# A change to a kernel

A Trainium2 kernel in raw Bass. Each change is traced through the code before it is run; then its result is given, and at the end why.

## The inputs

From the reference program:

~~~python
D_MODEL = 1024
BATCH = 1
SEQ = 512
DEPTH = 2
HEAD_DIM = 64
NSA_HEADS = 8
NSA_KV_GROUPS = 1
NSA_HPG = NSA_HEADS // NSA_KV_GROUPS
SB_HEADS = 4
SB_HEAD_DIM = 128
ROPE_THETA = 500000.0
ROT_DIM = HEAD_DIM // 4
CMP_BLOCK = 32
CMP_STRIDE = 16
CMP_HIDDEN = 256
SEL_BLOCK = 64
SEL_TOP_N = 8
WINDOW = 512
Q_BLOCK = 128
D_FF = 4 * D_MODEL
RMS_EPS = 1e-6
NSA_W = NSA_HEADS * HEAD_DIM
KV_W = NSA_KV_GROUPS * HEAD_DIM
SB_W = SB_HEADS * SB_HEAD_DIM
IN_W = NSA_W + 6 * KV_W + 3 * NSA_HEADS + 3 * SB_W + 2 * D_MODEL
GRID_W = 64
CTX_LEN = 256
N_MIXERS = 2
D_FF_2 = 4 * D_MODEL
N_MOD = 6
NORM_EPS = 1e-6
MLA_HEADS = 8
MLA_NOPE = 128
MLA_ROPE = 64
MLA_V = 128
MLA_Q_RANK = 384
MLA_KV_RANK = 256
ROPE_BASE = 10000.0
GLA_HEADS = 4
GLA_DK = D_MODEL // 2 // GLA_HEADS
GLA_DV = D_MODEL // GLA_HEADS
GLA_GATE_RANK = 16
GLA_TAU = 16.0
GLA_CHUNK = 64
_drawn_inputs = setup_inputs
def setup_inputs(seed=0):
    out = dict(first_inputs(seed))
    for name, value in second_inputs(seed + 1).items():
        if name != "x":
            out[name + "_2"] = value
    return out
def setup_inputs(seed=0):
    import zlib
    import numpy as np
    out = dict(_drawn_inputs(seed))
    spreads = {}
    factors = {'ctx_2': 2.671,
     'norm_g_2': 5.792,
     'mla_g_q_2': 8.0,
     'mla_g_kv_2': 8.0,
     'gla_b_gate_2': 6.349,
     'gla_g_o_2': 8.0}
    for name, (base, spread) in spreads.items():
        noise = np.random.default_rng([zlib.crc32(name.encode()), seed]).standard_normal(out[name].shape)
        drawn = base * np.exp(spread * noise) if base else spread * noise
        out[name] = jnp.asarray(drawn.astype(out[name].dtype))
    for name, factor in factors.items():
        out[name] = (out[name] * factor).astype(out[name].dtype)
    return out
~~~

## The kernel

This version passes the check below. Parts that the changes do not touch are left out, as marked.

~~~python
from contextlib import ExitStack, contextmanager
import numpy as np
import concourse.bass as bass
from concourse import mybir
F32 = mybir.dt.float32
F32R = mybir.dt.float32r
I32 = mybir.dt.int32
U32 = mybir.dt.uint32
ALU = mybir.AluOpType
ACT = mybir.ActivationFunctionType
AX_X = mybir.AxisListType.X
P = 128
D = 1024
KT = D // P
SEQ = 512
CTX = 256
TOK = SEQ + CTX
# ... lines 18 to 21 left out
HD = 64
# ... lines 23 to 26 left out
NCP = 32
QT = SEQ // P
UNITS_QKV = 10
UNITS_CMP = 4
UNITS_MERGE = 12
UNITS_OUT = 4
FF_GROUPS = 8
UNITS_FF = 4 * FF_GROUPS
UNITS_1 = UNITS_QKV + UNITS_MERGE + UNITS_OUT + UNITS_FF
# ... lines 36 to 42 left out
CONSTS = ["ident", "negtri", "negones", "ones", "sbneg", "sb01", "causal", "cmpneg", "cmpvis",
# ... lines 44 to 79 left out
    tok = np.arange(SEQ)
# ... lines 81 to 90 left out
def load_unit(sp, k, n, src, width=UNIT, it=0, per=0):
# ... lines 92 to 94 left out
    sp.dma_start(k.raw[:, n % 2, 0:width], src).then_inc(k.w_loaded[n % 2], 16)
# ... lines 96 to 104 left out
def unit_ready(pe, k, n, it=0, per=0):
    pe.wait_ge(k.w_lo, n + 1 + per * it)
def mm3(pe, outs, whi, wlo, xs, start, stop):
    for c, (out, (xhi, xlo)) in enumerate(zip(outs, xs)):
        pe.matmul(out, whi, xhi, start=start, stop=False)
        pe.matmul(out, whi, xlo, start=False, stop=False)
    for out, (xhi, xlo) in zip(outs, xs):
# ... lines 112 to 118 left out
def dense_tile(pe, k, outs, w_tiles, x_hi, x_lo, tok, x_wait=None):
    for i, (whi, wlo) in enumerate(w_tiles):
        if x_wait is not None:
# ... lines 122 to 131 left out
class Norm:
    NAMES = ("squared", "summed", "root", "column", "inverse", "diag", "spread")
    def __init__(self, k, name, src, kt, tok, bank, it=0, sems=None):
        self.k, self.src, self.kt, self.tok, self.bank, self.it = k, src, kt, tok, bank, it
        self.nt = tok // P
        self.name = name
        self.sems = sems or [k.sem(f"{name}_{s}") for s in self.NAMES]
        self.squared, self.summed, self.root, self.column, self.inverse, self.diag, self.spread = self.sems
        self.sums = self.rb = k.ps[:, bank * 512:bank * 512 + tok]
        self.stat = k.ps[:, 3584:3584 + self.nt]
    def at(self, it):
        return Norm(self.k, self.name, self.src, self.kt, self.tok, self.bank, it, self.sems)
    def act_square(self, act, t):
        k, tok = self.k, self.tok
        if t >= 2:
# ... lines 147 to 162 stand in the diff
        for c0, w in chunks(self.tok):
            last = pe.matmul(self.sums[:, c0:c0 + w], k.c["ones"], k.sqt[:, t % 2, c0:c0 + w],
                             start=t == 0, stop=t == self.kt - 1)
        last.then_inc(self.summed, 1)
# ... lines 167 to 172 stand in the diff
                             start=True, stop=True)
        last.then_inc(self.column, 1)
        for j in range(self.nt):
            pe.wait_ge(self.diag, j + 1 + self.nt * self.it)
            last = pe.matmul(self.rb[:, j * P:(j + 1) * P], self.k.c["ones"], self.k.diag[:, j * P:(j + 1) * P],
# ... lines 178 to 188 left out
class Normed:
    def __init__(self, k, name, norm, hi, lo, parts):
        self.k, self.norm, self.hi, self.lo, self.parts = k, norm, hi, lo, parts
        self.scaled, self.hi_done, self.lo_done = [k.sem(f"{name}_{s}") for s in ("scaled", "hi_done", "lo_done")]
    def dve(self, dve):
        k, n = self.k, self.norm
        kt = n.kt
        np_ = len(self.parts)
        def lo(t):
            dve.wait_ge(self.hi_done, np_ * (t + 1))
            for c0, w, scale, shift in self.parts:
                src = k.sqt[:, t % 2, c0:c0 + w]
                hi = self.hi[:, t, c0:c0 + w].bitcast(F32)
                dst = self.lo[:, t, c0:c0 + w]
                if shift is None:
                    dve.tensor_tensor(dst, src, hi, ALU.subtract).then_inc(self.lo_done, 1)
# ... lines 205 to 217 left out
    def act(self, act):
        k, n = self.k, self.norm
        np_ = len(self.parts)
        for t in range(n.kt):
            act.wait_ge(self.scaled, np_ * (t + 1))
            for c0, w, scale, shift in self.parts:
                act.activation(self.hi[:, t, c0:c0 + w], k.sqt[:, t % 2, c0:c0 + w], ACT.Identity,
                               bias=0.0 if shift is None else shift[:, t:t + 1]).then_inc(self.hi_done, 1)
    def pe_wait(self, pe, t):
        pe.wait_ge(self.lo_done, len(self.parts) * (t + 1))
class Residual:
    def __init__(self, k, name, norm, x, parts):
        self.k, self.norm, self.x, self.parts = k, norm, x, parts
        self.scaled, self.even, self.odd = [k.sem(f"{name}_{s}") for s in ("scaled", "even", "odd")]
    def add(self, e, t, sem):
        n = self.norm
        e.wait_ge(self.scaled, len(self.parts) * (t + 1))
        e.tensor_tensor(self.x[:, t, 0:n.tok], self.x[:, t, 0:n.tok], n.src[:, t, 0:n.tok], ALU.add).then_inc(sem, 1)
# ... lines 236 to 264 left out
def stage_qkv(nc, k, b, stream, first_unit):
    norm = Norm(k, "n1", k.x, KT, SEQ, 5)
    normed = Normed(k, "h1", norm, k.hhi, k.hlo, [(0, SEQ, b.g[:, 0, :], None)])
# ... lines 268 to 276 stand in the diff
        def _(pe):
            norm.pe_all(pe)
# ... lines 279 to 281 left out
            for u in range(1, UNITS_QKV):
                n = n0 + u
                unit_ready(pe, k, n)
                if u < UNITS_QKV - 2:
                    for m in range(2):
                        if j >= ring:
                            pe.wait_ge(taken, j - ring + 1)
# ... lines 289 to 292 left out
                else:
                    for t in range(QT):
                        pe.wait_ge(taken, j - ring + 1)
# ... lines 296 to 301 left out
                        j += 1
        @block.vector
# ... lines 304 to 309 stand in the diff
        @block.scalar
        def _(act):
            norm.act_all(act)
            normed.act(act)
            j = 0
            def out(pairs, scale=1.0):
# ... lines 316 to 320 left out
                last.then_inc(taken, 1)
# ... lines 322 to 346 left out
def stage_rope(nc, k, b):
    turned, half1, half2, rotated = k.sem("rope_turned"), k.sem("rope_cos"), k.sem("rope_sin"), k.sem("rope_done")
    gated, flipped = k.sem("gate_sigmoid"), k.sem("value_flipped")
    srcs = [b.q[:, i, :] for i in range(4)] + [b.kk[:, i, :] for i in range(2)]
    dsts = [b.qr[:, i, :] for i in range(4)] + [b.kr[:, i, :] for i in range(2)]
    b.cw_loaded, b.small_loaded = [k.sem(f"cmp_w_loaded{u}") for u in range(4)], k.sem("cmp_small_loaded")
    with nc.Block() as block:
        @block.sync
        def _(sp):
            for u in range(2):
                sp.dma_start(b.cw[:, u, :], b.cw_src[u]).then_inc(b.cw_loaded[u], 16)
            for c in range(2):
                for r in range(2 if c == 0 else 1):
                    sp.dma_start(b.w2[:, c, :, 64 * r:64 * r + 64],
                                 b.w2_src[c].rearrange("(h p) n -> p h n", p=P)).then_inc(b.small_loaded, 16)
                sp.dma_start(b.pe[:, c, :], b.pe_src[c]).then_inc(b.small_loaded, 16)
            for u in range(2, 4):
                sp.dma_start(b.cw[:, u, :], b.cw_src[u]).then_inc(b.cw_loaded[u], 16)
        @block.tensor
        def _(pe):
            for i, src in enumerate(srcs):
                pe.matmul(k.ps[:, i * 512:(i + 1) * 512], k.c["rope_perm"], src, start=True, stop=True).then_inc(turned, 1)
            for t in range(QT):
                pe.transpose(k.ps[:, 3072 + t * P:3072 + (t + 1) * P], b.vv[:, t * P:(t + 1) * P], k.c["ident"]).then_inc(flipped, 1)
            pe.wait_ge(gated, 1)
            for t in range(QT):
                pe.transpose(k.ps[:, 3584 + t * 24:3584 + (t + 1) * 24], b.gate_t[0:24, t * P:(t + 1) * P],
                             k.c["ident"][0:24, 0:24]).then_inc(flipped, 1)
        @block.gpsimd
        def _(pool):
            for i, src in enumerate(srcs):
                if i >= 2:
                    pool.wait_ge(rotated, i - 1)
                pool.tensor_tensor(k.sqt[:, i % 2, 0:SEQ], src, b.cos, ALU.mult).then_inc(half1, 1)
        @block.vector
        def _(dve):
            for i, dst in enumerate(dsts):
                dve.wait_ge(turned, i + 1)
                if i:
                    dve.wait_ge(rotated, i)
                dve.tensor_tensor(k.acc[:, 0:SEQ], k.ps[:, i * 512:(i + 1) * 512], b.sin, ALU.mult).then_inc(half2, 1)
                dve.wait_ge(half2, i + 1)
                dve.wait_ge(half1, i + 1)
                dve.tensor_tensor(dst, k.acc[:, 0:SEQ], k.sqt[:, i % 2, 0:SEQ], ALU.add).then_inc(rotated, 1)
        @block.scalar
        def _(act):
            act.activation(b.gate_t[0:24, :], b.gate_t[0:24, :], ACT.Sigmoid).then_inc(gated, 1)
            act.wait_ge(flipped, QT)
            act.activation(b.v[:, :, :].rearrange("p a b -> p (a b)"), k.ps[:, 3072:3584], ACT.Copy)
            act.wait_ge(flipped, 2 * QT)
            act.activation(b.gate[:, :, :].rearrange("p a b -> p (a b)"), k.ps[:, 3584:3584 + 96], ACT.Copy)
def stage_compress(nc, k, b):
    added, hidden, gelu, turned, copied, outs_ready = (
        k.sem(f"cmp_{s}") for s in ("pe_added", "hidden", "gelu", "turned", "copied", "out"))
    half = CMP_T // 4
    with nc.Block() as block:
        @block.vector
        def _(dve):
            dve.wait_ge(b.small_loaded, 80)
            for c in range(2):
                view = b.kv_cmp[:, c, :].rearrange("p (c r) -> p r c", r=CMP_S)
                for h in range(2):
                    dve.tensor_tensor(b.blk[:, c, h * half:(h + 1) * half, 0:NC],
                                      view[:, 0:CMP_S:2, h:h + NC],
                                      b.pe[:, c, h * half:(h + 1) * half].unsqueeze(2).to_broadcast([P, half, NC]),
                                      ALU.add).then_inc(added, 1)
        @block.tensor
        def _(pe):
            def first_layer(c):
                for u in range(2):
                    pe.wait_ge(added, 2 * c + u + 1)
# ... lines 418 to 442 left out
        def _(act):
# ... lines 444 to 446 left out
            for c in range(2):
                act.wait_ge(turned, c + 1)
                src = k.ps[:, 1024 + 512 * c:1024 + 512 * c + 2 * NCP].rearrange("p (h c) -> p h c", c=NCP)
# ... lines 450 to 516 left out
def stage_causal_attention(nc, k, b, ada):
# ... lines 518 to 525 left out
    with nc.Block() as block:
# ... lines 527 to 658 left out
        def _(act):
            with act.Fori(0, HEADS // 2) as it:
                def exps(u):
# ... lines 662 to 665 left out
                    for br in range(2):
                        a = (u % 2) * 1024 + br * 512
                        last = act.activation(b.p[:, u % 2, br, 0:w], k.ps[:, a:a + w], ACT.Exp,
                                              bias=b.sst[:, u % 2, 1, br:br + 1], scale=HD ** -0.5,
# ... lines 670 to 699 left out
def stage_stick_breaking(nc, k, b):
# ... lines 701 to 706 left out
    with nc.Block() as block:
# ... lines 708 to 748 left out
        def _(pe):
            pe.wait_ge(s["staged"], 1)
            for j in order:
                pe.matmul(k.ps[:, j * 512:j * 512 + SEQ - j * P], b.kst[:, j * P:(j + 1) * P],
                          b.sbq[:, 0, j * P:SEQ], start=True, stop=True).then_inc(s["scored"], 1)
            with pe.Fori(0, SBH - 1) as it:
                head(pe, it, False)
            head(pe, SBH - 1, True)
# ... lines 757 to 779 left out
        def head_a(act, it, last_head):
# ... lines 781 to 789 left out
            for i, j in enumerate(order):
                sp = b.sp[:, j, j * P:SEQ]
                act.wait_ge(s["expd"], QT * it + i + 1)
                act.activation(sp, sp, ACT.Ln, bias=1.0).then_inc(s["logd"], 1)
            if not last_head:
                stage_keys(act, it + 1)
            act.wait_ge(s["summed"], it)
# ... lines 797 to 801 left out
        def _(act):
            stage_keys(act, 0)
            with act.Fori(0, SBH - 1) as it:
                head_a(act, it, False)
            head_a(act, SBH - 1, True)
def stage_merge(nc, k, b, stream, n0):
    names = ("ready", "taken_a", "taken_v", "gates", "part", "mixed", "hi_done", "lo_done")
    s = {n: k.sem(f"mg_{n}") for n in names}
    TURNS, PAIRS = 2, 2
    per = UNITS_MERGE // TURNS
    with nc.Block() as block:
        @block.sync
        def _(sp):
            with sp.Fori(0, TURNS) as it:
                for u in range(per):
                    load_unit(sp, k, n0 + u + 2, stream(n0 + u + 2 + per * it), it=it, per=per)
# ... lines 818 to 868 left out
        def _(dve):
            split_lo(dve, k, n0)
            split_lo(dve, k, n0 + 1)
            def turn(it, last_turn):
                for pr in range(PAIRS):
                    base = PAIRS * it + pr
                    for u in range(3):
                        if u == 2:
# ... lines 877 to 890 left out
                            for m in range(2):
                                dve.wait_ge(s["hi_done"], 2 * base + m + 1)
                                i = 4 * it + 2 * pr + m
                                dve.tensor_tensor(b.mlo[:, i, :], b.mt[:, m, :], b.mhi[:, i, :].bitcast(F32),
# ... lines 895 to 898 left out
                            split_lo(dve, k, n0 + 3 * pr + u + 2, it=it, per=per)
            with dve.Fori(0, TURNS - 1) as it:
# ... lines 901 to 907 stand in the diff
        @block.sync
        def _(sp):
            for n in range(n0 + 2, min(n0 + 4 + 2, last_unit)):
                load_unit(sp, k, n, stream(n))
        @block.tensor
        def _(pe):
            for j in range(KT):
                if j % 2 == 0:
                    unit_ready(pe, k, n0 + j // 2)
                if j >= ring:
                    pe.wait_ge(taken, j - ring + 1)
# ... lines 919 to 924 stand in the diff
                split_lo(dve, k, n0 + u)
        @block.scalar
# ... lines 927 to 943 stand in the diff
    ring = 4
    T1, T2 = 4, KT
    last_u = n0 + UNITS_FF
    with nc.Block() as block:
        @block.sync
        def _(sp):
            with sp.Fori(0, FF_GROUPS - 1) as it:
                for u in range(4):
                    load_unit(sp, k, n0 + u + 2, stream(n0 + u + 2 + 4 * it), it=it, per=4)
            for n in range(last_u - 2, min(last_u + 2, last_unit)):
                load_unit(sp, k, n, stream(n))
        @block.gpsimd
        def _(pool):
# ... lines 957 to 967 stand in the diff
                    if j in (0, 2, 4, 8):
                        unit_ready(pe, k, n, it, 4)
                    if j < T1:
                        if not first:
                            pe.wait_ge(s["added"], T2 * it - (T1 - 1 - j))
                    elif j < 2 * T1:
                        pe.wait_ge(s["relu"], T1 * it + (j - T1) + 1)
                    else:
                        pe.wait_ge(s["added"], T2 * it + j - 2 * T1 + 1)
                    _, outs = tile_out(k, j % ring, tok)
                    if j < T1:
                        last = dense_tile(pe, k, outs, unit_tiles(k, n, 0, KT, 256, j % 2), k.hhi, k.hlo, tok)
                    else:
# ... lines 981 to 992 stand in the diff
                def hidden_hi(j):
                    act.wait_ge(s["squared"], T1 * it + j + 1)
                    act.activation(hid_hi[:, j, 0:tok], k.sqt[:, j % 2, 0:tok], ACT.Copy).then_inc(s["hid_hi"], 1)
                for j in range(T1):
                    act.wait_ge(s["ready"], (T1 + T2) * it + j + 1)
                    base, _ = tile_out(k, j % ring, tok)
                    if j >= 2:
                        act.wait_ge(s["hid_lo"], T1 * it + j - 1)
                    act.activation(k.sqt[:, j % 2, 0:tok], k.ps[:, base:base + tok], ACT.Relu).then_inc(s["relu"], 1)
                    hidden_hi(j)
                    if j % 2:
                        split_hi(act, k, n0 + j // 2 + 2, (s["ready"], (T1 + T2) * it + j + 1), it=it, per=4)
                if not last_group:
                    split_hi(act, k, n0 + 4, (s["ready"], (T1 + T2) * it + 8), it=it, per=4)
                    split_hi(act, k, n0 + 5, (s["ready"], (T1 + T2) * it + 12), it=it, per=4)
# ... lines 1008 to 1013 stand in the diff
            n_post.dve_all(dve)
            res.dve(dve)
            n_pre.dve_all(dve)
            normed.dve(dve)
            def group(it, first, last_group):
                for j in range(T1):
                    dve.wait_ge(s["relu"], T1 * it + j + 1)
                    sq = k.sqt[:, j % 2, 0:tok]
                    dve.tensor_tensor(sq, sq, sq, ALU.mult).then_inc(s["squared"], 1)
                    dve.wait_ge(s["hid_hi"], T1 * it + j + 1)
                    dve.tensor_tensor(hid_lo[:, j, 0:tok], sq, hid_hi[:, j, 0:tok].bitcast(F32),
                                      ALU.subtract).then_inc(s["hid_lo"], 1)
                    if j % 2:
                        split_lo(dve, k, n0 + j // 2 + 2, it=it, per=4)
                for j in range(T2):
                    dve.wait_ge(s["ready"], (T1 + T2) * it + T1 + j + 1)
                    base, _ = tile_out(k, (T1 + j) % ring, tok)
                    src = k.ps[:, base:base + tok]
                    if first:
                        dve.tensor_copy(y[:, j, 0:tok], src).then_inc(s["added"], 1)
                    else:
                        dve.tensor_tensor(y[:, j, 0:tok], src, y[:, j, 0:tok], ALU.add).then_inc(s["added"], 1)
                    if j % 4 == 3 and not last_group:
                        split_lo(dve, k, n0 + 4 + j // 4, it=it, per=4)
            group(0, True, False)
            with dve.Fori(1, FF_GROUPS - 1) as it:
# ... lines 1040 to 1055 stand in the diff
            res.dve(dve)
# ... lines 1057 to 1064 stand in the diff
    c3 = float(np.float32(two_pi - c1 - c2))
    with nc.Block() as block:
        @block.sync
# ... lines 1068 to 1073 stand in the diff
            def link(ins):
                nonlocal n
# ... lines 1076 to 1082 left out
            for i, (dst, shift) in enumerate(((b.sin, 0.0), (b.cos, float(np.pi / 2)))):
# ... lines 1084 to 1087 left out
                link(dve.scalar_tensor_tensor(dst, turns, -c2, dst, ALU.mult, ALU.add))
                link(dve.scalar_tensor_tensor(dst, turns, -c3, dst, ALU.mult, ALU.add))
                link(dve.tensor_scalar(dst, dst, shift, None, ALU.add))
                link(dve.tensor_scalar(dst, dst, float(np.float32(np.pi)) , -float(np.float32(np.pi)), ALU.min, ALU.max))
            dve.sem_inc(sined, 1)
        @block.scalar
        def _(act):
# ... lines 1095 to 1100 stand in the diff
MLA_SCALE = float(192 ** -0.5)
def stage_modulation(nc, k, b, a, stream):
    loaded, biased, scales = k.sem("mod_loaded"), k.sem("mod_biased"), k.sem("mod_scales")
    with nc.Block() as block:
        @block.sync
        def _(sp):
            for dst, src in ((b.ada_b, a["ada_b"]), (b.g, a["norm_g2"]), (b.axial, a["axial"]), (b.g_q, a["g_q"]),
                             (b.g_kv, a["g_kv"]), (b.g_o, a["g_o"])):
                sp.dma_start(dst, src).then_inc(loaded, 16)
            load_unit(sp, k, 0, stream(0))
            load_unit(sp, k, 1, stream(1))
# ... lines 1112 to 1123 left out
def parts_of(b, layer, norm, tok, shift=None):
    out = []
    for v, (c0, w) in enumerate(((0, SEQ), (SEQ, CTX))):
        if c0 < tok:
            part = (c0, w, b.sc[:, 4 * layer + norm, :, v])
            out.append(part if shift is None else part + (b.mod[:, 6 * layer + shift, :, v],))
    return out
def stage_norm_dense(nc, k, name, stream, n0, n_units, width, cols, out, tok, parts):
    norm = Norm(k, f"{name}_n", k.x, KT, tok, 5)
    normed = Normed(k, f"{name}_h", norm, k.hhi, k.hlo, parts)
    ready, taken = k.sem(f"{name}_ready"), k.sem(f"{name}_taken")
    ring, per = 4, cols // P
    with nc.Block() as block:
        @block.sync
        def _(sp):
            for n in range(n0 + 2, n0 + n_units + 2):
                load_unit(sp, k, n, stream(n))
        @block.tensor
        def _(pe):
# ... lines 1143 to 1145 left out
            for j in range(per, n_units * per):
                if j % per == 0:
                    unit_ready(pe, k, n0 + j // per)
                if j >= ring:
                    pe.wait_ge(taken, j - ring + 1)
# ... lines 1151 to 1154 left out
        def _(dve):
            split_first(dve, k, n0, min(n_units, 2), width)
            norm.dve_all(dve)
            normed.dve(dve)
            for u in range(2, n_units):
                split_lo(dve, k, n0 + u, width)
        @block.scalar
        def _(act):
            norm.act_all(act)
            normed.act(act)
            for j in range(n_units * per):
                act.wait_ge(ready, j + 1)
                base, _ = tile_out(k, j % ring, tok)
                act.activation(out[:, j, 0:tok], k.ps[:, base:base + tok], ACT.Copy).then_inc(taken, 1)
                if j % per == per - 1 and j // per + 2 < n_units:
                    split_hi(act, k, n0 + j // per + 2, (ready, j + 1), width)
    return n0 + n_units
def stage_norm(nc, k, name, src, kt, hi, lo, scale):
    norm = Norm(k, f"{name}_n", src, kt, TOK, 5)
# ... lines 1174 to 1176 left out
        def _(pe):
            norm.pe_all(pe)
        @block.vector
        def _(dve):
            norm.dve_all(dve)
            normed.dve(dve)
        @block.scalar
        def _(act):
            norm.act_all(act)
            normed.act(act)
def stage_key_rope_values(nc, k, b, src, stream, n0):
    turned, half1, half2 = k.sem("kr_turned"), k.sem("kr_cos"), k.sem("kr_sin")
    ready, taken = k.sem("values_ready"), k.sem("values_taken")
    ring, outs = 4, [(t, g) for t in range(TOK // P) for g in range(2)]
    with nc.Block() as block:
        @block.sync
        def _(sp):
            load_unit(sp, k, n0 + 2, stream(n0 + 2))
        @block.tensor
        def _(pe):
            pe.matmul(k.ps[:, 0:SEQ], k.c["axial_perm"], src[:, 0:SEQ], start=True, stop=True).then_inc(turned, 1)
            unit_ready(pe, k, n0)
            for j, (t, g) in enumerate(outs):
                if j >= ring:
                    pe.wait_ge(taken, j - ring + 1)
# ... lines 1202 to 1209 left out
        def _(pool):
            pool.tensor_tensor(k.sqt[:, 0, 0:SEQ], src[:, 0:SEQ], b.axial[:, 0, :], ALU.mult).then_inc(half1, 1)
        @block.scalar
        def _(act):
            split_hi(act, k, n0)
            act.activation(b.krope[:, SEQ:TOK], src[:, SEQ:TOK], ACT.Copy)
            act.wait_ge(turned, 1)
            act.wait_ge(half1, 1)
            for j, (t, g) in enumerate(outs):
                act.wait_ge(ready, j + 1)
                base = (1 + j % ring) * 512
                act.activation(b.v[:, t, g * 512:(g + 1) * 512], k.ps[:, base:base + 512], ACT.Copy).then_inc(taken, 1)
        @block.vector
        def _(dve):
            dve.wait_ge(turned, 1)
            dve.tensor_tensor(k.acc[:, 0:SEQ], k.ps[:, 0:SEQ], b.axial[:, 1, :], ALU.mult).then_inc(half2, 1)
            split_lo(dve, k, n0)
            dve.wait_ge(half2, 1)
            dve.wait_ge(half1, 1)
            dve.tensor_tensor(b.krope[:, 0:SEQ], k.acc[:, 0:SEQ], k.sqt[:, 0, 0:SEQ], ALU.add)
# ... lines 1230 to 1243 left out
        def _(sp):
            with sp.Fori(0, MH // 2) as it:
                for hd in range(2):
                    load_unit(sp, k, n0 + hd + 2, stream(n0 + hd + 2 + 2 * it), it=it, per=2)
# ... lines 1248 to 1308 left out
        def _(pe):
            queries(pe, 0, 0, 0)
            with pe.Fori(0, MH // 2 - 1) as it:
                for hd in range(2):
                    head(pe, hd, 2 * it + hd, it, False)
            for hd in range(2):
                head(pe, hd, MH - 2 + hd, MH // 2 - 1, hd == 1)
        @block.gpsimd
        def _(pool):
            with pool.Fori(0, MH) as H:
                pool.wait_ge(s["raw"], H + 1)
                pool.tensor_tensor(b.qcos, b.qraw, b.axial[:, 0, :], ALU.mult).then_inc(s["half1"], 1)
# ... lines 1321 to 1371 left out
        def _(dve):
            split_lo(dve, k, n0, MLA_U)
            prepare(dve, 0)
            with dve.Fori(0, MH // 2 - 1) as it:
                for hd in range(2):
                    head_v(dve, hd, 2 * it + hd, it, False)
            for hd in range(2):
                head_v(dve, hd, MH - 2 + hd, MH // 2 - 1, hd == 1)
# ... lines 1380 to 1417 left out
        def _(act):
            split_hi(act, k, n0, width=MLA_U)
            take_queries(act, 0)
            with act.Fori(0, MH // 2 - 1) as it:
                for hd in range(2):
                    head_a(act, hd, 2 * it + hd, it, False)
            for hd in range(2):
                head_a(act, hd, MH - 2 + hd, MH // 2 - 1, hd == 1)
    return n0 + MH
def stage_gla_heads(nc, k, b, a, stream, n0):
# ... lines 1428 to 1445 left out
    PS_A, PS_S, PS_O, PS_T = (0, 1024), (512, 1536), (2048, 2560), (2048, 3072)
    BIG = 3e38
    with nc.Block() as block:
        @block.sync
        def _(sp):
            with sp.Fori(0, GH) as it:
                sp.wait_ge(s["biased"], 2 * it)
                sp.dma_start(b.w2s, a["gla_w2"][it]).then_inc(s["small"], 16)
                sp.dma_start(b.bias, a["gla_b"][it]).then_inc(s["small"], 16)
                for u in range(4):
                    load_unit(sp, k, n0 + u + 2, stream(n0 + u + 2 + 4 * it), it=it, per=4)
        @block.tensor
        def _(pe):
            with pe.Fori(0, GH) as it:
                norm = b.o_norm.at(it)
# ... lines 1461 to 1544 left out
        def _(pool):
            pool.memset(b.y, 0.0).then_inc(s["zeroed"], 1)
            with pool.Fori(0, GH) as it:
                for d in range(2):
                    pool.wait_ge(s["decays"], 2 * it + d + 1)
                    pool.wait_ge(s["taken_k"], it + 1)
                    pool.tensor_tensor(tail[d], tail[d], b.k, ALU.mult).then_inc(s["tilted_p"], 1)
        def turn_v(dve, it, last_turn):
            norm = b.o_norm.at(it)
# ... lines 1554 to 1590 left out
            for i in range(STEPS):
                for d in range(2):
# ... lines 1593 to 1595 left out
                    src = k.ps[:, PS_S[d]:PS_S[d] + 256]
# ... lines 1597 to 1624 left out
        def _(dve):
            split_lo(dve, k, n0)
            split_lo(dve, k, n0 + 1)
            with dve.Fori(0, GH - 1) as it:
                turn_v(dve, it, False)
            turn_v(dve, GH - 1, True)
# ... lines 1631 to 1635 left out
        def turn_a(act, it, last_turn):
            norm = b.o_norm.at(it)
# ... lines 1638 to 1649 left out
            for d in range(2):
                act.wait_ge(s["exp1"], 2 * it + d + 1)
                act.activation(tail[d], tail[d], ACT.Ln, bias=1.0).then_inc(s["logd"], 1)
            v_pair(act, 0, P0)
            for d in range(2):
# ... lines 1655 to 1657 left out
                src = cum[0][:, 0:SEQ] if d == 0 else b.kt[:, 1, :]
                act.activation(b.qt[:, d, :], src, ACT.Exp, scale=inv_tau)
                act.activation(tail[d], tail[d], ACT.Exp, scale=inv_tau)
                act.activation(b.kt[:, d, :], src, ACT.Exp, scale=-inv_tau).then_inc(s["decays"], 1)
# ... lines 1662 to 1664 left out
            for m in range(2):
                act.wait_ge(s["projected"], P0 + 6 + m)
                act.activation(b.sr[:, m, :], k.ps[:, R_AT[m]:R_AT[m] + 512], ACT.Silu).then_inc(s["taken_r"], 1)
# ... lines 1668 to 1673 left out
            act.wait_ge(s["summed"], it + 1)
            act.activation(b.of[:, 0, :], k.ps[:, PS_O[0]:PS_O[0] + 512], ACT.Copy).then_inc(s["o_out"], 1)
            act.activation(b.of[:, 1, :], k.ps[:, PS_O[1]:PS_O[1] + 512], ACT.Copy).then_inc(s["o_out"], 1)
            norm.act_all(act, lambda e, t: e.wait_ge(s["o_out"], 2 * it + t + 1))
# ... lines 1678 to 1683 left out
        def _(act):
            split_hi(act, k, n0)
            split_hi(act, k, n0 + 1)
            with act.Fori(0, GH - 1) as it:
                turn_a(act, it, False)
            turn_a(act, GH - 1, True)
    return n0 + U_GLA * GH
def second_block(nc, k, a):
    at = k.at
    b = Bag()
    stream = lambda n: a["stream2"][n]
# ... lines 1695 to 1710 left out
    hid_hi, hid_lo = at("hid_hi2", [P, 4, TOK], F32R, 127), at("hid_lo2", [P, 4, TOK], F32R, 139)
# ... lines 1712 to 1732 left out
    c.qt, c.kt = at("q_tilt", [P, 2, SEQ], F32, 138), at("k_tilt", [P, 2, SEQ], F32, 142)
# ... lines 1734 to 1736 left out
    c.w2s, c.bias, c.decay = at("gate2", [64, P], F32, 59.25), at("gate_bias", [P, 2], F32, 59.8125), at("decay", [P, 2, 12], F32, 59.875)
# ... lines 1738 to 1740 left out
    r_set = k.sem("reset_set")
    with nc.Block() as block:
        @block.vector
        def _(dve):
            dve.memset(c.reset, 1.0).then_inc(r_set, 1)
            dve.wait_ge(r_set, 1)
# ... lines 1747 to 1754 stand in the diff
    a["axial"] = axial_table()
    a["cvec"] = np.stack([col(g["c_2"][0]), col(g["c_ctx_2"])], 2)
# ... lines 1757 to 1776 left out
    wq, wk, wv, wr, wo = (g[f"gla_w_{c}_2"][0] for c in "qkvro")
# ... lines 1778 to 1794 left out
def first_block(nc, k, a):
    at = k.at
    b = Bag()
    k.hhi, k.hlo = at("h_hi_1", [P, KT, SEQ], F32R, 60), at("h_lo_1", [P, KT, SEQ], F32R, 76)
# ... lines 1799 to 1805 stand in the diff
    b.qr, b.kr = at("qr", [P, 4, SEQ], F32, 141), at("kr", [P, 2, SEQ], F32, 149)
    b.v, b.gate = at("v", [P, QT, P], F32, 153), at("gate", [P, QT, 24], F32, 155)
# ... lines 1808 to 1820 left out
    b.sp, b.tot, b.a = at("sp", [P, QT, SEQ], F32, 121), at("tot", [P, QT + 1, SEQ], F32, 129), at("sba", [P, QT, SEQ], F32, 139)
    b.kst, b.vst = at("kst", [P, SEQ], F32, 147), at("vst", [P, QT, P], F32, 149)
    b.oshi, b.oslo = at("os_hi", [P, 4, SEQ], F32R, 175), at("os_lo", [P, 4, SEQ], F32R, 183)
    b.mhi, b.mlo = at("m_hi", [P, KT, SEQ], F32R, 129), at("m_lo", [P, KT, SEQ], F32R, 145)
    b.gt, b.mt = at("gt", [P, 4, SEQ], F32, 161), at("mt", [P, 2, SEQ], F32, 169)
    y = at("y1", [P, KT, SEQ], F32, 161)
    hid_hi, hid_lo = at("hid_hi1", [P, 4, SEQ], F32R, 129), at("hid_lo1", [P, 4, SEQ], F32R, 137)
# ... lines 1828 to 1839 stand in the diff
        rings(k, "qkv", 175)
        n = stage_qkv(nc, k, b, stream, 0)
        stage_rope(nc, k, b)
        stage_compress(nc, k, b)
        stage_cmp_attention(nc, k, b)
        stage_causal_attention(nc, k, b, lambda n: a["ada_w"][layer, n])
# ... lines 1846 to 1856 stand in the diff
        k.scope = (es, [])
        def sem(name):
            stack, sems = k.scope
            sems.append(stack.enter_context(nc.semaphore(name)))
            return sems[-1]
# ... lines 1862 to 1869 left out
                    def _(sp):
                        for s in [*k.scope[1], *more]:
                            sp.sem_clear(s)
                k.scope = outer
        k.sem, k.sem_scope = sem, sem_scope
        k.w_loaded = [sem(f"w_loaded{i}") for i in range(2)]
        k.w_hi, k.w_lo = sem("w_hi"), sem("w_lo")
        k.ps = es.enter_context(nc.psum_tensor("ps", [P, 4096], F32))[:]
        origin = -(-nc.sbuf_base // 32) * 32
# ... lines 1879 to 1885 stand in the diff
        k.sqt, k.acc, k.diag = at("sq", [P, 2, TOK], F32, 47), at("acc", [P, TOK], F32, 53), at("diag", [P, TOK], F32, 56)
# ... lines 1887 to 1916 stand in the diff
def units(w, kt, cols, n):
    w = np.concatenate([w, np.zeros((w.shape[0], n * cols - w.shape[1]), w.dtype)], 1) if w.shape[1] < n * cols else w
    return w.reshape(kt, P, n, cols).transpose(2, 1, 0, 3).reshape(n, P, kt * cols)
def mlp_units(w1, w2):
    out = []
    for g in range(FF_GROUPS):
# ... lines 1923 to 1965 left out
~~~

## The check

Each version is built for the chip and then run in the instruction-level simulator with its race detector on. The run must end, and the outputs must be finite and agree with the reference within bounds. A version can fail by a data race, a semaphore race, a deadlock, NaN or inf, wrong values, a read of memory that it has not written, or a refusal by the build. The simulator fills memory that was never written with NaN and refuses most reads of bytes that still belong to an earlier tile.

## Change 1, to the kernel above

~~~diff
--- before.py
+++ after.py
@@ -147,16 +147,20 @@
             act.wait_ge(self.summed, t - 1 + self.kt * self.it)
         act.activation(k.sqt[:, t % 2, 0:tok], self.src[:, t, 0:tok], ACT.Square,
                        scale=float((self.kt * P) ** -0.5)).then_inc(self.squared, 1)
+    def act_table(self, act):
+        act.activation(self.k.tiny, self.k.c["ones"][:, 0:1], ACT.Sqrt)
+    def act_root(self, act):
+        act.wait_ge(self.summed, self.kt * (self.it + 1))
+        act.activation(self.k.root[:, 0:self.tok], self.sums[0:1, :], ACT.Sqrt,
+                       bias=self.k.c["eps"][0:1, 0:1]).then_inc(self.root, 1)
     def act_all(self, act, before=None):
         for t in range(self.kt):
             if before is not None:
                 before(act, t)
             self.act_square(act, t)
             if t == 0:
-                act.activation(self.k.tiny, self.k.c["ones"][:, 0:1], ACT.Sqrt)
-        act.wait_ge(self.summed, self.kt * (self.it + 1))
-        act.activation(self.k.root[:, 0:self.tok], self.sums[0:1, :], ACT.Sqrt,
-                       bias=self.k.c["eps"][0:1, 0:1]).then_inc(self.root, 1)
+                self.act_table(act)
+        self.act_root(act)
     def pe_add(self, pe, t):
         k = self.k
         pe.wait_ge(self.squared, t + 1 + self.kt * self.it)
@@ -167,6 +171,8 @@
     def pe_all(self, pe):
         for t in range(self.kt):
             self.pe_add(pe, t)
+        self.pe_spread(pe)
+    def pe_spread(self, pe):
         pe.wait_ge(self.root, 1 + self.it)
         for j in range(self.nt):
             last = pe.matmul(self.stat[:, j:j + 1], self.k.root[:, j * P:(j + 1) * P], self.k.c["ones"][0:1, 0:1],
@@ -268,9 +274,11 @@
     ready, taken = k.sem("qkv_ready"), k.sem("qkv_taken")
     ring, tiles = 4, 2 * UNITS_QKV - 4 + 2 * QT
     n0 = first_unit
+    g_loaded = k.sem("g_loaded")
     with nc.Block() as block:
         @block.sync
         def _(sp):
+            sp.dma_start(b.g, b.g_src).then_inc(g_loaded, 16)
             for n in range(n0, n0 + UNITS_QKV + 2):
                 load_unit(sp, k, n, stream(n))
         @block.tensor
@@ -304,6 +312,7 @@
         def _(dve):
             split_first(dve, k, n0)
             norm.dve_all(dve)
+            dve.wait_ge(g_loaded, 16)
             normed.dve(dve)
             for u in range(2, UNITS_QKV):
                 split_lo(dve, k, n0 + u)
@@ -901,7 +910,7 @@
                 turn(it, False)
             turn(TURNS - 1, True)
     return n0 + UNITS_MERGE
-def stage_project(nc, k, name, stream, n0, xhi, xlo, y, tok, last_unit):
+def stage_project(nc, k, name, stream, n0, xhi, xlo, y, tok, last_unit, y_norm=None):
     ready, taken = k.sem(f"{name}_ready"), k.sem(f"{name}_taken")
     ring = 4
     with nc.Block() as block:
@@ -919,6 +928,11 @@
                 _, outs = tile_out(k, j % ring, tok)
                 last = dense_tile(pe, k, outs, unit_tiles(k, n0 + j // 2, 0, KT, 256, j % 2), xhi, xlo, tok)
                 last.then_inc(ready, 1)
+                if y_norm and j >= 2:
+                    y_norm.pe_add(pe, j - 2)
+            if y_norm:
+                y_norm.pe_add(pe, KT - 2)
+                y_norm.pe_add(pe, KT - 1)
         @block.vector
         def _(dve):
             for u in range(4):
@@ -927,17 +941,22 @@
         def _(act):
             split_hi(act, k, n0)
             split_hi(act, k, n0 + 1)
+            if y_norm:
+                y_norm.act_table(act)
             for j in range(KT):
                 act.wait_ge(ready, j + 1)
                 base, _ = tile_out(k, j % ring, tok)
                 act.activation(y[:, j, 0:tok], k.ps[:, base:base + tok], ACT.Copy).then_inc(taken, 1)
+                if y_norm:
+                    act.wait_ge(taken, j + 1)
+                    y_norm.act_square(act, j)
                 if j % 2 and j // 2 + 2 < 4:
                     split_hi(act, k, n0 + j // 2 + 2, (ready, j + 1))
     return n0 + 4
-def stage_mlp(nc, k, name, stream, n0, y, hid_hi, hid_lo, tok, post, pre, last_unit):
+def stage_mlp(nc, k, name, stream, n0, y, hid_hi, hid_lo, tok, post, pre, last_unit, y_norm=None, post_norm=None):
     names = ("ready", "relu", "squared", "hid_hi", "hid_lo", "added")
     s = {n: k.sem(f"{name}_{n}") for n in names}
-    n_post = Norm(k, f"{name}_p", y, KT, tok, 1)
+    n_post = post_norm or Norm(k, f"{name}_p", y, KT, tok, 1)
     res = Residual(k, f"{name}_r", n_post, k.x, post)
     n_pre = Norm(k, f"{name}_q", k.x, KT, tok, 5)
     normed = Normed(k, f"{name}_h", n_pre, k.hhi, k.hlo, pre)
@@ -957,11 +976,14 @@
             res.pool(pool)
         @block.tensor
         def _(pe):
-            n_post.pe_all(pe)
+            if post_norm is None:
+                n_post.pe_all(pe)
+            else:
+                n_post.pe_spread(pe)
             n_pre.pe_all(pe)
             unit_ready(pe, k, n0)
             first_tiles(pe, k, n0, 256, 2, tok, lambda i: normed.pe_wait(pe, i), s["ready"])
-            def group(it, first):
+            def group(it, first, last_group=False):
                 for j in range(2 if first else 0, T1 + T2):
                     u = j // 2 if j < T1 else 2 + (j - T1) // 4
                     n = n0 + u
@@ -981,12 +1003,21 @@
                         last = dense_tile(pe, k, outs, unit_tiles(k, n, 0, 4, 512, (j - T1) % 4), hid_hi, hid_lo, tok,
                                           (lambda i: pe.wait_ge(s["hid_lo"], T1 * it + i + 1)) if j == T1 else None)
                     last.then_inc(s["ready"], 1)
+                    if last_group and y_norm and j >= T1 + 2:
+                        y_norm.pe_add(pe, j - T1 - 2)
+                if last_group and y_norm:
+                    y_norm.pe_add(pe, KT - 2)
+                    y_norm.pe_add(pe, KT - 1)
             group(0, True)
-            with pe.Fori(1, FF_GROUPS) as it:
+            with pe.Fori(1, FF_GROUPS - 1) as it:
                 group(it, False)
+            group(FF_GROUPS - 1, False, True)
         @block.scalar
         def _(act):
-            n_post.act_all(act)
+            if post_norm is None:
+                n_post.act_all(act)
+            else:
+                n_post.act_root(act)
             n_pre.act_all(act, res.wait)
             normed.act(act)
             def group(it, last_group):
@@ -1008,6 +1039,11 @@
             with act.Fori(0, FF_GROUPS - 1) as it:
                 group(it, False)
             group(FF_GROUPS - 1, True)
+            if y_norm:
+                y_norm.act_table(act)
+                for t in range(KT):
+                    act.wait_ge(s["added"], T2 * (FF_GROUPS - 1) + t + 1)
+                    y_norm.act_square(act, t)
         @block.vector
         def _(dve):
             split_first(dve, k, n0)
@@ -1040,16 +1076,22 @@
                 group(it, False, False)
             group(FF_GROUPS - 1, False, True)
     return last_u
-def stage_residual(nc, k, name, y, tok, post):
-    norm = Norm(k, f"{name}_p", y, KT, tok, 5)
+def stage_residual(nc, k, name, y, tok, post, y_norm=None):
+    norm = y_norm or Norm(k, f"{name}_p", y, KT, tok, 5)
     res = Residual(k, f"{name}_r", norm, k.x, post)
     with nc.Block() as block:
         @block.tensor
         def _(pe):
-            norm.pe_all(pe)
+            if y_norm is None:
+                norm.pe_all(pe)
+            else:
+                norm.pe_spread(pe)
         @block.scalar
         def _(act):
-            norm.act_all(act)
+            if y_norm is None:
+                norm.act_all(act)
+            else:
+                norm.act_root(act)
         @block.vector
         def _(dve):
             norm.dve_all(dve)
@@ -1057,8 +1099,9 @@
         @block.gpsimd
         def _(pool):
             res.pool(pool)
-def stage_rope_tables(nc, k, b, positions, inv_freq):
+def stage_rope_tables(nc, k, b, positions, inv_freq, inputs):
     loaded, chain, sined = k.sem("rt_loaded"), k.sem("rt_chain"), k.sem("rt_sin")
+    inputs_loaded = k.sem("inputs_loaded")
     two_pi = 2 * np.pi
     c1 = float(np.float32(6.28125))
     c2 = float(np.round((two_pi - c1) * 2 ** 21) / 2 ** 21)
@@ -1068,6 +1111,9 @@
         def _(sp):
             sp.dma_start(b.pos_i, positions.partition_broadcast(P)).then_inc(loaded, 16)
             sp.dma_start(b.inv, inv_freq).then_inc(loaded, 16)
+            for dst, src in inputs:
+                sp.dma_start(dst, src).then_inc(inputs_loaded, 16)
+            sp.wait_ge(inputs_loaded, 16 * len(inputs))
         @block.vector
         def _(dve):
             n = 0
@@ -1095,6 +1141,8 @@
             act.wait_ge(sined, 1)
             act.activation(b.sin, b.sin, ACT.Sin)
             act.activation(b.cos, b.cos, ACT.Sin)
+            act.wait_ge(inputs_loaded, 16 * len(inputs))
+            act.activation(k.cv, k.cv, ACT.Silu)
 U_DOWN, U_GATE = 3, 1
 U_GLA = 4
 UNITS_2 = U_DOWN + 1 + MH + 4 + UNITS_FF + U_GATE + U_GLA * GH + UNITS_FF
@@ -1747,8 +1795,9 @@
             dve.memset(c.reset.rearrange("p (c i) -> p c i", i=CH)[:, :, 0:1], 0.0)
     n = stage_gla_heads(nc, k, c, a, stream, n)
     hid_hi, hid_lo = at("hid_hi3", [P, 4, SEQ], F32R, 114), at("hid_lo3", [P, 4, SEQ], F32R, 122)
-    n = stage_mlp(nc, k, "mlp1", stream, n, c.y, hid_hi, hid_lo, SEQ, parts_of(b, 1, 1, SEQ), parts_of(b, 1, 2, SEQ, 3), UNITS_2)
-    stage_residual(nc, k, "mlp1r", c.y, SEQ, parts_of(b, 1, 3, SEQ))
+    y_norm = Norm(k, "mlp1_norm", c.y, KT, SEQ, 5)
+    n = stage_mlp(nc, k, "mlp1", stream, n, c.y, hid_hi, hid_lo, SEQ, parts_of(b, 1, 1, SEQ), parts_of(b, 1, 2, SEQ, 3), UNITS_2, y_norm)
+    stage_residual(nc, k, "mlp1r", c.y, SEQ, parts_of(b, 1, 3, SEQ), y_norm)
     assert n == UNITS_2
 def second_arrays(g, a):
     col = lambda v: np.ascontiguousarray(v.reshape(-1, P).T)
@@ -1799,7 +1848,8 @@
     b.cos, b.sin = at("rope_cos", [P, SEQ], F32, 92), at("rope_sin", [P, SEQ], F32, 94)
     b.g, b.inv = at("norm_g1", [P, 4, KT], F32, 96), at("rope_inv", [P, 1], F32, 96.25)
     b.pos_i = at("positions_i", [P, SEQ], I32, 97)
-    stage_rope_tables(nc, k, b, a["positions"], a["inv_freq"])
+    stage_rope_tables(nc, k, b, a["positions"], a["inv_freq"],
+                      [(k.x[:, :, 0:SEQ], a["x"]), (k.x[:, :, SEQ:TOK], a["ctx"]), (k.consts, a["consts"]), (k.cv, a["cvec"])])
     b.sbq, b.sbk, b.sbv = at("sbq", [P, 4, SEQ], F32, 97), at("sbk", [P, 4, SEQ], F32, 105), at("sbv", [P, QT, 512], F32, 113)
     b.q, b.kk, b.vv = at("q", [P, 4, SEQ], F32, 121), at("kk", [P, 2, SEQ], F32, 129), at("vv", [P, SEQ], F32, 133)
     b.kv_cmp, b.gate_t = at("kv_cmp", [P, 2, SEQ], F32, 135), at("gate_t", [24, SEQ], F32, 139)
@@ -1828,12 +1878,7 @@
     with nc.Fori(0, DEPTH) as layer, k.sem_scope(*k.w_loaded, k.w_hi, k.w_lo):
         stream = lambda n: a["stream1"][layer, n]
         k.layer = layer
-        g_loaded = k.sem("g_loaded")
-        with nc.Block() as block:
-            @block.sync
-            def _(sp):
-                sp.dma_start(b.g, a["norm_g"][layer]).then_inc(g_loaded, 16)
-                sp.wait_ge(g_loaded, 16)
+        b.g_src = a["norm_g"][layer]
         b.w2_src = [a["cmp_w2"][layer, c] for c in range(2)]
         b.cw_src = [a["cmp_w1"][layer, u] for u in range(UNITS_CMP)]
         b.pe_src = [a["cmp_pe"][layer, c] for c in range(2)]
@@ -1846,11 +1891,12 @@
         stage_stick_breaking(nc, k, b)
         rings(k, "mix", 97)
         n = stage_merge(nc, k, b, stream, n)
-        n = stage_project(nc, k, "wo", stream, n, b.mhi, b.mlo, y, SEQ, UNITS_1)
+        wo_norm, ff_norm = Norm(k, "wo_norm", y, KT, SEQ, 5), Norm(k, "ff_norm", y, KT, SEQ, 5)
+        n = stage_project(nc, k, "wo", stream, n, b.mhi, b.mlo, y, SEQ, UNITS_1, wo_norm)
         n = stage_mlp(nc, k, "ff", stream, n, y, hid_hi, hid_lo, SEQ,
-                      [(0, SEQ, b.g[:, 1, :])], [(0, SEQ, b.g[:, 2, :], None)], UNITS_1)
+                      [(0, SEQ, b.g[:, 1, :])], [(0, SEQ, b.g[:, 2, :], None)], UNITS_1, ff_norm, wo_norm)
         assert n == UNITS_1
-        stage_residual(nc, k, "ffr", y, SEQ, [(0, SEQ, b.g[:, 3, :])])
+        stage_residual(nc, k, "ffr", y, SEQ, [(0, SEQ, b.g[:, 3, :])], ff_norm)
 def build(nc, a):
     with ExitStack() as es:
         k = Bag()
@@ -1879,7 +1925,7 @@
         def at(name, shape, dt, kb):
             return nc.alloc_sbuf_tensor_at(name, shape, dt, offset=origin + int(kb * 1024))[:]
         k.at = at
-        consts = at("consts", [P, len(CONSTS) * P], F32, 0)
+        k.consts = consts = at("consts", [P, len(CONSTS) * P], F32, 0)
         k.c = {n: consts[:, i * P:(i + 1) * P] for i, n in enumerate(CONSTS)}
         k.x = at("x", [P, KT, TOK], F32, 7)
         k.raw = at("w_raw", [P, 2, UNIT], F32, 31)
@@ -1887,30 +1933,14 @@
         k.nst, k.root = at("norm_stat", [P, 8], F32, 59), k.acc[0:1, :]
         k.tiny = at("tiny", [P, 1], F32, 207.75)
         k.cv, k.mod = at("cvec", [P, KT, 2], F32, 59.25), at("mod", [P, ADA_TURNS * KT * 2], F32, 207)
-        start = sem("inputs_loaded")
-        with nc.Block() as block:
-            @block.sync
-            def _(sp):
-                sp.dma_start(k.x[:, :, 0:SEQ], a["x"]).then_inc(start, 16)
-                sp.dma_start(k.x[:, :, SEQ:TOK], a["ctx"]).then_inc(start, 16)
-                sp.dma_start(consts, a["consts"]).then_inc(start, 16)
-                sp.dma_start(k.cv, a["cvec"]).then_inc(start, 16)
-                sp.wait_ge(start, 64)
-            @block.scalar
-            def _(act):
-                act.wait_ge(start, 64)
-                act.activation(k.cv, k.cv, ACT.Silu)
-        if FIRST:
-            first_block(nc, k, a)
-        if SECOND:
-            second_block(nc, k, a)
+        first_block(nc, k, a)
+        second_block(nc, k, a)
         stored = sem("stored")
         with nc.Block() as block:
             @block.sync
             def _(sp):
                 sp.dma_start(a["out"], k.x[:, :, 0:SEQ]).then_inc(stored, 16)
                 sp.wait_ge(stored, 16)
-FIRST, SECOND = True, True
 def feature_major(t):
     n, d = t.shape
     return np.ascontiguousarray(t.T.reshape(d // P, P, n).transpose(1, 0, 2))
~~~

### Trace

**Step 1. Hunks, in order.**
1. `Norm` splits out `act_table` (writes `k.tiny`) and `act_root` (reads `sums`, writes `k.root`).
2. `pe_all` splits out `pe_spread` (`stat`, then `rb`).
3. `stage_qkv`: `b.g` is loaded here; semaphore `g_loaded`, awaited by DVE.
4. `stage_project`: optional `y_norm`, with `pe_add(j - 2)` on PE and `act_square(j)` on ACT.
5. `stage_mlp`: `post_norm` replaces the bank 1 `n_post`; `y_norm` is summed in the last group, which is peeled from the PE loop.
6. `stage_residual`: may take a ready norm.
7. `stage_rope_tables`: loads x, ctx, consts and cvec; Silu on `k.cv` moves here.
8. Second block: `mlp1_norm`, bank 5.
9. First block: `wo_norm` and `ff_norm`, both bank 5; the old load block goes.
10. `build`: the input block and the flags go.

**Step 2. Input loads.** The removed block held `sp.wait_ge(start, 64)` and ACT's wait. Now SP waits 16 * 4 = 64 and ACT waits 64 before Silu. Printed readers of `k.x` and `k.c` come in later blocks. The rope block's printed DVE lines touch `dst` and `turns` only. The lines that form `turns` are left out. `k.cv` at 59.25 KiB and `b.inv` at 96.25 KiB are disjoint.

**Step 3. `b.g`.** SP loads 4 * 8 floats per partition. DVE waits `g_loaded` at 16 before `normed.dve`, the printed consumer of `b.g[:, 0, :]`. ACT has shift None and does not read `b.g`. Later users of `b.g[:, 1..3, :]` are in later blocks. The semaphore is made inside `k.sem_scope`, whose printed end clears its list, so layer 1 counts from 0.

**Step 4. `stage_project` counts.** Could the delayed sums lock? At j = 0, ACT copies y tile 0 (`taken` 1), waits 1, and squares (`squared` 1). PE issues tiles 0, 1 and 2, then `pe_add(0)`, which needs `squared` 1. At j = 2, ACT's square waits `summed >= t - 1` = 1, supplied by `pe_add(0)`. PE reached that after tile 2, which needed no `taken`. At j = 4, PE needs `taken` 1, then `pe_add(2)` needs `squared` 3; ACT has no dependence on tile 5 there. At j = 7, PE needs `taken` 4 and `pe_add(5)` needs `squared` 6. The two trailing adds take `squared` 7 and 8, and `summed` ends at 8. No cycle forms. `act.wait_ge(taken, j + 1)` also covers ACT reading the y tile it just wrote.

**Step 5. Last MLP group.** With it = 7, T2 * it = 56. ACT finishes hidden tiles 0..3 and waits `added` 57 for y tile 0. DVE adds that after the PE tile j = 4. PE reaches `pe_add(0)` after j = 6, needing `squared` 1. ACT's square 2 needs `summed` 1 and `added` 59, both reachable. `sqt` reuse is ordered: `added` 57 follows DVE's last `hid_lo` operation in its queue, and the waited count implies that operation's predecessors on this path through `hid_lo` and PE. PE now runs groups 0, 1..6 and 7, the same eight as before.

**Step 6. Banks of the sums while tiles run.** `Norm` with bank 5 and tok 512 takes columns 2560..3071; `stat` starts at 3584, bank 7. Would the ring of four hit bank 5? `tile_out` is left out. The previous code already runs first tiles beside bank 5 reads, but slots 2 and 3 cannot be placed from the printed lines. No finding rests on this.

**Step 7. Two norms inside `stage_mlp`.** Before, `n_post` was `Norm(k, f"{name}_p", y, KT, tok, 1)`: columns 512..1023. `n_pre` is `Norm(k, f"{name}_q", k.x, KT, tok, 5)`: columns 2560..3071. Now `n_post` is `wo_norm`, made with bank 5. Both `rb` of the first and `sums` of the second are therefore `k.ps[:, 2560:3072]`, since `self.sums = self.rb`.

PE runs `n_post.pe_spread`, which fills bank 5 with the broadcast inverse root. It then runs `n_pre.pe_all`. Its t = 0 matmul has `start=t == 0`, overwriting all 512 columns of that bank.

**Step 8. What holds PE back until the last reader of `rb`?** `pe_add(0)` waits only `squared` 1 of `n_pre`. ACT supplies it after `res.wait(act, 0)`. `Residual.add` waits `scaled >= len(parts) * (t + 1)`, which for t = 0 is 1, then adds y tile 0 into x tile 0 and increments `even` or `odd`. The increment is per tile. The add uses `n.src`, scaled in place by DVE one tile at a time.

So once tiles 0 and 1 are scaled: DVE adds tile 0, ACT squares x tile 0, PE starts the sum in bank 5. Tiles 2 to 7 still need the post norm's broadcast. DVE has at that point at most passed a few of them, and nothing it finishes is awaited by PE beyond `squared`. At the middle trip, square t = 4 waits x tile 4, but the overwrite happened at t = 0.

**Step 9. Could DVE read a copy of `rb` instead?** The bodies of `dve_all`, `Residual.dve` and `Residual.wait` are left out. The printed parts point to a direct read: `rb` has a completion semaphore `spread` and no name for a copy. The old choice of bank 1 against 5 in this stage alone keeps the two apart. `res.wait` is called through `before(act, t)`, so it takes a tile number. `k.acc` holds `k.root` in row 0.

With a direct read, PE writes and DVE reads the same bank and quadrants unordered. The Trainium skill's PSUM page says such an overlap raises a collision error and that engines must be guarded by bank and quadrant. Wrong broadcasts would follow as well, but the unordered pair comes first.

**Step 10. The other shared banks.** `ff_norm` begins its sums in group 7, after `n_pre.rb` was used to form h, which all first tiles awaited through `lo_done`. That is closed. `stage_residual` has one norm only. The second block's final MLP passes no `post_norm`, so its `n_post` keeps bank 1; its `y_norm` is like `ff_norm`.

**Step 11. Weighing.** Loads and counts close. The first fault expected is in layer 0's `stage_mlp`: `n_pre.pe_add(0)` overwrites bank 5 while DVE still scales later y tiles by `wo_norm.rb`. It requires only that nothing orders PE after the remaining tiles, which the per-tile pipeline leaves open. A data race is forecast; the hidden DVE bodies leave some doubt.

Verdict before the run: it fails with a data race (chance of passing: 12 in 100).

### Result

The version failed with a data race.

~~~text
PsumBankConflict: PSUM bank conflict (core 0): PE WRITE(ps) and the earlier DVE READ(ps) both use PSUM bank 5, partitions 0-31, and nothing orders them: the earlier instruction is DVE instruction #472 and engine PE is only synchronized with DVE instructions through #467.
Prior Instruction I-4689 : DVE TensorScalarPtr out=[dt.float32@y1_179_set+2560:[[4096, 128], [1, 512]]] in=[dt.float32@y1_179_set+2560:[[4096, 128], [1, 512]], dt.float32@norm_g1_63_set+13:[[32, 128], [1, 1]], dt.float32@ps_set+2560:[[4096, 128], [1, 512]]] op0=AluOpType.mult reverse0=False op1=AluOpType.mult reverse1=False apply_transpose=False is_tensor_scalar_addr=False is_scalar_tensor_tensor=True is_tensor_tensor_scan=False negate_second_output=False  update:S[ff_r_scaled]++1
Current Instruction I-3778 :  PE Matmult wait:S[ff_q_squared]>=1 out=[dt.float32@ps_set+2560:[[4096, 128], [1, 512]]] in=[dt.float32@sq_52_set:[[1536, 128], [1, 512]], dt.float32@consts_49_set+384:[[1792, 128], [1, 128]]] start_tensor_calc=True stop_tensor_calc=False tile_size=(128, 128) tile_position=(0, 0)  update:S[ff_q_summed]++1
~~~

## Trying a fix

Steps 7 and 8 found it: `ff_q_squared` at 1 releases PE's first `n_pre` sum into bank 5 (`ps` 2560), while DVE #472, updating `ff_r_scaled`, reads `wo_norm.rb` there. PE is synchronized only through #467. With `post_norm`, `n_pre` needs another bank: 6, columns 3072..3583.

~~~diff
--- before.py
+++ after.py
@@ -959,5 +959,5 @@
     n_post = post_norm or Norm(k, f"{name}_p", y, KT, tok, 1)
     res = Residual(k, f"{name}_r", n_post, k.x, post)
-    n_pre = Norm(k, f"{name}_q", k.x, KT, tok, 5)
+    n_pre = Norm(k, f"{name}_q", k.x, KT, tok, 5 if post_norm is None else 6)
     normed = Normed(k, f"{name}_h", n_pre, k.hhi, k.hlo, pre)
     ring = 4
~~~

The sums and broadcast of `n_pre` leave bank 5 to `wo_norm`, and 512 columns from 3072 end where `stat` begins. Only the call with `post_norm` moves, and its `tok` is 512. The risk is `tile_out`: slots 0 and 1 of the first tiles must likely avoid bank 6, while later slots follow all `lo_done` counts. A later fault that the early stop hid remains possible. Chance of passing: 85 in 100.

The patched version passed the check.

The run confirms that no conflict remains in the simulator; the patched version was not run on a chip. The patch cures the fault, adds no wait and keeps the overlap and the whole change. That slots 0 and 1 avoid bank 6 was a guess at the left-out `tile_out`; the pass supports it but does not print the placement. Another place to mend is PE: a wait for the eighth `scaled` count before `n_pre.pe_all`, at the cost of the overlap.

## Why change 1 failed

The deciding rule, in the message and the PSUM page, is that two engines on one bank and quadrant need an order. Before the change, `Norm(k, f"{name}_p", y, KT, tok, 1)` put `n_post` in bank 1, so the overlap of PE and DVE was on different banks.

A chip could be harmed too (not run): the PSUM page gives a collision error and wrong reads, and later tiles could be scaled by partial sums of x's squares.

The trace in hindsight. Steps 7 and 8 decided it. One claim in step 8 has no support: "DVE has at that point at most passed a few of them". No printed line sets such a bound, and the message's earlier read, at `y1` offset 2560 = 5 * 512, is of tile 5, the sixth of eight. The race does not depend on it.

Step 9 inferred a direct read of `rb` from printed parts, since the DVE bodies are left out; the message shows `ps` as a DVE operand. Step 6 left `tile_out` open. The pass of the patched version, with `wo_norm` and `ff_norm` still in bank 5 and `n_pre` in bank 6 for the call with `post_norm`, settles that doubt for the simulator only.

To carry over. When a change passes a ready norm into a stage that builds its own, compare the PSUM banks of both. If they match, check that the second norm's first matmul is ordered, directly or through other engines' waits, after the last read of the first norm's broadcast, not just after the read for its first tile. The same holds for any two engines that use one bank and quadrant, whatever the tensors are.
